# A change to a kernel

A Trainium2 kernel in raw Bass. Each change is traced through the code before it is run; then its result is given, and at the end why.

## The inputs

From the reference program:

~~~python
D_MODEL = 1024
BATCH = 1
SEQ = 256
DEPTH = 1
HEAD_DIM = 64
N_HEADS_MOBA = 8
N_HEADS_RWKV = 8
W_MOBA = N_HEADS_MOBA * HEAD_DIM
W_RWKV = N_HEADS_RWKV * HEAD_DIM
MOBA_BLOCK = 256
MOBA_TOPK = 3
Q_CHUNK = 32
NUM_BUCKETS = 32
MAX_DISTANCE = 1024
D_FF = 2816
DECAY_LORA = 64
AAA_LORA = 64
GATE_LORA = 160
RMS_EPS = 1e-6
GN_EPS = HEAD_DIM * 1e-5
IN_COLS = 3 * W_MOBA + 3 * W_RWKV + 2 * D_MODEL
kernel_name = "hybrid_moba_rwkv7_macaron"
_drawn_inputs = setup_inputs
def setup_inputs(seed: int = 0) -> dict:
    key = jax.random.key(seed)
    ks = iter(jax.random.split(key, 48))
    L, D = DEPTH, D_MODEL
    nrm = lambda shape, s: s * jax.random.normal(next(ks), shape, jnp.float32)
    uni = lambda shape, lo, hi: jax.random.uniform(next(ks), shape, jnp.float32, lo, hi)
    return {
        "x": jax.random.normal(next(ks), (BATCH, SEQ, D), jnp.float32),
        "rel_bias": nrm((NUM_BUCKETS, N_HEADS_MOBA), 0.1),
        "norm_ffn1": 1.0 + nrm((L, D), 0.05),
        "ffn1_gate": _dense(next(ks), (L, D, D_FF), D),
        "ffn1_up": _dense(next(ks), (L, D, D_FF), D),
        "ffn1_down": _dense(next(ks), (L, D_FF, D), D_FF),
        "norm_mix": 1.0 + nrm((L, D), 0.05),
        "w_in": _dense(next(ks), (L, D, IN_COLS), D),
        "mix_rkv": uni((L, 3, W_RWKV), 0.0, 1.0),
        "mix_wag": uni((L, 3, D), 0.0, 1.0),
        "w_lora_a": _dense(next(ks), (L, D, DECAY_LORA), D),
        "w_lora_b": _dense(next(ks), (L, DECAY_LORA, W_RWKV), DECAY_LORA, 0.1),
        "w0": uni((L, W_RWKV), -6.5, -1.5),
        "a_lora_a": _dense(next(ks), (L, D, AAA_LORA), D),
        "a_lora_b": _dense(next(ks), (L, AAA_LORA, W_RWKV), AAA_LORA, 0.1),
        "a0": nrm((L, W_RWKV), 0.1),
        "g_lora_a": _dense(next(ks), (L, D, GATE_LORA), D),
        "g_lora_b": _dense(next(ks), (L, GATE_LORA, W_RWKV), GATE_LORA),
        "k_k": 0.85 + nrm((L, W_RWKV), 0.05),
        "k_a": 1.0 + nrm((L, W_RWKV), 0.05),
        "r_k": nrm((L, N_HEADS_RWKV, HEAD_DIM), 0.1),
        "ln_x_w": 1.0 + nrm((L, W_RWKV), 0.05),
        "ln_x_b": nrm((L, W_RWKV), 0.02),
        "proj_a": _dense(next(ks), (L, W_MOBA, D), W_MOBA),
        "proj_b": _dense(next(ks), (L, W_RWKV, D), W_RWKV),
        "w_out": _dense(next(ks), (L, D, D), D),
        "norm_ffn2": 1.0 + nrm((L, D), 0.05),
        "ffn2_gate": _dense(next(ks), (L, D, D_FF), D),
        "ffn2_up": _dense(next(ks), (L, D, D_FF), D),
        "ffn2_down": _dense(next(ks), (L, D_FF, D), D_FF),
        "norm_final": 1.0 + nrm((D,), 0.05),
    }
def setup_inputs(seed=0):
    import zlib
    import numpy as np
    out = dict(_drawn_inputs(seed))
    spreads = {}
    factors = {'rel_bias': 6.669,
     'w_lora_a': 8.0,
     'w_lora_b': 8.0,
     'a_lora_a': 4.762,
     'a_lora_b': 4.783,
     'a0': 4.563,
     'k_k': 5.559,
     'k_a': 3.994,
     'ln_x_w': 4.118,
     'ln_x_b': 8.0,
     'norm_ffn2': 2.935}
    for name, (base, spread) in spreads.items():
        noise = np.random.default_rng([zlib.crc32(name.encode()), seed]).standard_normal(out[name].shape)
        drawn = base * np.exp(spread * noise) if base else spread * noise
        out[name] = __import__('jax').numpy.asarray(drawn.astype(out[name].dtype))
    for name, factor in factors.items():
        out[name] = (out[name] * factor).astype(out[name].dtype)
    return out
~~~

## The kernel

This version passes the check below. Parts that the changes do not touch are left out, as marked.

~~~python
from contextlib import ExitStack
import concourse.bass as bass
from concourse import mybir
import numpy as np
F32 = mybir.dt.float32
F32R = mybir.dt.float32r
ALU = mybir.AluOpType
ACT = mybir.ActivationFunctionType
P = 128
T = 256
D = 1024
KD = D // P
# ... lines 13 to 15 left out
H = 8
HD = 64
WM = H * HD
HT = WM // P
C = 64
NCH = T // C
# ... lines 22 to 57 left out
def shape_constants():
# ... lines 59 to 62 left out
    mats = {
        "ident": eye, "mean_d": np.full((P, P), 1.0 / D),
        "head_sum": i // HD == j // HD, "head_mean": (i // HD == j // HD) / HD,
# ... lines 66 to 69 left out
    inner = {"sui": a == b, "centre": (a == b) - 1.0 / HD, "low_a": a < b, "low_r": a <= b, "g2": (a // 2 == b // 2) & (a > b)}
# ... lines 71 to 83 left out
    c[:H, C_NEG:C_NEG + 384] = np.where(dist < 0, NEG, 0.0)[None, :]
    return c
SIGNALS = """
x_in0 x_in1 w0_mid w0_in w1_in vec_in first_in const_in gain1_in gain1_T gain1_ready vecT x_T x_loaded vec_ready
# ... lines 88 to 91 left out
lora_a_in lora_in lora_mix lora_sub lora_hi lora_lo lora_done pads_zero
mix_taken gate_sigmoid
tg_done tw_ready lora_sum tg_ready
z_done a_done g_done sig_w a_ready g_ready decay_ready
# ... lines 96 to 102 stand in the diff
st_done st_ready y_in y_done late_hi
sq_even sq_odd gained_y gvar gstd gscale gspread yb_ready yb_hi yb_lo
proj_a pa_in0 pa_in1 pa_hi pa_lo merged m_hi m_lo x_mix
final_T final_copied final_copied_act out_stored
""".split()
def trunk(nc, A, consts, out):
    bias_dram = nc.dram_tensor("bias_rows", (H, 16, 384), F32, kind="Internal").ap()
    with ExitStack() as ctx:
        def sb(name, shape, dt=F32, scope=ctx):
            return scope.enter_context(nc.sbuf_tensor(name, shape, dt))
        sg = {n: ctx.enter_context(nc.semaphore(n)) for n in SIGNALS}
        w_landed = [ctx.enter_context(nc.semaphore(f"w_landed{i}")) for i in range(2)]
        two = [ctx.enter_context(nc.psum_tensor(f"two{i}", [P, 2, 512], F32)) for i in range(4)]
        bank = [two[i // 2][:, i % 2] for i in range(8)]
# ... lines 117 to 125 left out
        bias_sb = sb("bias_sb", [H, 384])
        idle = sb("idle", [P, 74])
        def mat(name):
            return cst[:, CCOL[name]:CCOL[name] + P]
        def inner(name):
            return cst[:, KCOL[name]:KCOL[name] + C].unsqueeze(1).to_broadcast([P, 2 * HT, C])
        def inner4(name):
            return cst[:, KCOL[name]:KCOL[name] + C].unsqueeze(1).unsqueeze(1).to_broadcast([P, 2, HT, C])
# ... lines 134 to 137 left out
        def solved(c, s):
            return two[1 + c][:].rearrange("p J (j s t) -> p J j s t", j=HT, s=2)[:, :, :, s]
        ident = mat("ident")
        rstd2 = rstd[:, 0:T].unsqueeze(1).to_broadcast([P, 2, T])
        def v(name, i):
            return vec[:, VECS[name][0] + i:VECS[name][0] + i + 1]
        with ExitStack() as sc:
# ... lines 145 to 156 left out
            rel = sb("rel", [NB, H], scope=sc)
            tok = sb("tok", [P, 8], scope=sc)
        with ExitStack() as mix:
            def mb(name, shape, dt=F32, scope=mix):
                return sb(name, shape, dt, scope)
# ... lines 162 to 164 left out
            dec = mb("dec", [P, HT * NCH, C + 1])
            one = mb("one", [P, HT * NCH, C + 1])
            run = mb("run", [P, HT * NCH, C + 1])
            kkn = mb("kkn", [P, HT, T])
            tmp = mb("tmp", [P, HT, T])
            aa = mb("aa", [P, HT, T])
            AR = mb("AR", [P, 2, HT, T])
            kt = mb("kt", [P, HT, T])
            gg = mb("gg", [P, HT, T])
            gates = mb("gates", [P, 2 * KD, T])
            yahi = mb("yahi", [P, HT, T], F32R)
# ... lines 176 to 182 stand in the diff
            psi = dec[:].rearrange("p a b -> p (a b)")[:, 0:1024].rearrange("p (r J j n) -> p r J j n", r=2, J=2, j=HT)
            bc, kc = kkn, tmp
            flat = gates[:].rearrange("p m t -> p (m t)")
            rkv = flat[:, 0:3 * HT * (T + 1)].rearrange("p (m t) -> p m t", t=T + 1)
            sum_g, tg1 = flat[:, 3084:3598], flat[0:2 * (GL - P), 3600:3600 + T]
            flat = AR[:].rearrange("p a j t -> p (a j t)")
            sum_wa, flat_e = flat[:, 0:2 * (T + 1)], flat[:, 1040:1040 + T + 2]
            sum_e = flat_e[0:2 * (GL - P)]
            run_t = run[:, :, 1:C + 1]
# ... lines 192 to 198 stand in the diff
                flat = out_tok[:].rearrange("p a d -> p (a d)")
                s_g = flat[:, 0:KD * GL].rearrange("p (c n) -> p c n", c=KD)
                m_g = [flat[:, KD * GL:KD * GL + 4 * GL].rearrange("p (c n) -> p c n", c=4),
                       idec[:].rearrange("p a b -> p (a b)")[:, 0:4 * GL].rearrange("p (c n) -> p c n", c=4)]
                flat = x_tok[:].rearrange("p a d -> p (a d)")
                s_wa = flat[:, 0:KD * P].rearrange("p (c n) -> p c n", c=KD)
                m_wa = flat[:, KD * P:2 * KD * P].rearrange("p (c n) -> p c n", c=KD)
                flat = run[:].rearrange("p a b -> p (a b)")
                lwB, laB = flat[0:DL, 0:WM], flat[DL:DL + AL, 0:WM]
                flat = gg[:].rearrange("p j t -> p (j t)")
                lgB0, lgB1 = flat[:, 0:WM], flat[0:2 * (GL - P), WM:WM + 2 * P]
            tokens_scope = mix.enter_context(ExitStack())
            vt = mb("vt", [P, 2, 2, HT, C], scope=tokens_scope)
            AXX = mb("AXX", [P, 4, 2, HT, C], scope=tokens_scope)
            AX, X1 = AXX[:, 0:2], AXX[:, 2:4]
            with ExitStack() as sc:
                bias = mb("bias", [P, H, T], scope=sc)
                lg = mb("lg", [P, 2, 3 * P], scope=sc)
                pt = mb("pt", [P, 2, 3 * P], scope=sc)
                stat = mb("stat", [P, H, 8], scope=sc)
                qk = mb("qk", [P, 2 * HT, T], scope=sc)
                va = AXX[:].rearrange("p a J j t -> p a (J j t)")[:, 2:4]
            with ExitStack() as sc:
# ... lines 222 to 226 left out
                gs = mb("gs", [P, 2, 2 * H], scope=sc)
                BR = mb("BR", [P, 2, 2, 2, HT, C], scope=sc)
                RR, bct = BR[:, 0], BR[:, 1]
                kct = mb("kct", [P, 2, 2, HT, C], scope=sc)
                TT = vv[:].rearrange("p j t -> p (j t)").rearrange("p (J j s t) -> p s J j t", s=2, J=2, j=HT)
                TTs = vv[:].rearrange("p j t -> p (j t)").rearrange("p (J j a) -> p J j a", J=2, j=HT)
                IU = kkn[:].rearrange("p j t -> p (j t)").rearrange("p (s J j t) -> p s J j t", s=2, J=2, j=HT)
# ... lines 234 to 240 stand in the diff
                mg = mb("mg", [P, KD, T], scope=sc)
                mhi = mb("mhi", [P, KD, T], F32R, scope=sc)
                mlo = mb("mlo", [P, KD, T], F32R, scope=sc)
# ... lines 244 to 247 left out
        X_BANKS = (2, 3, 6, 7)
# ... lines 249 to 262 left out
        def vector_rows(engine, name, signal):
            (at, cols), src = VECS[name], A[name]
            flat = {1: "d -> d", 2: "l d -> (l d)", 3: "l a d -> (l a d)"}[len(src.shape)]
            src = (src if len(src.shape) == 1 else src.rearrange(flat)).rearrange("(c p) -> c p", p=P)
            engine.dma_start(vec_rows[at:at + cols, :], src).then_inc(signal, 16)
        block = ctx.enter_context(nc.Block())
        @block.sync
        def _(sp):
            def load(n, half, slot, src, kts=KD, first=0):
                if not isinstance(n, int) or n >= 2:
                    sp.wait_ge(sg["lo_ready"], n - 1)
                sp.dma_start(raw[slot][:, first:first + kts], src).then_inc(w_landed[slot], 16)
            xs = A["x"][0].rearrange("(j p) d -> p j d", p=P)
            sp.dma_start(cst[:, 0:C_FIRST], consts[:, 0:C_FIRST]).then_inc(sg["first_in"], 16)
# ... lines 277 to 279 left out
            for f, base, down in FFN:
# ... lines 281 to 306 left out
                if f == 0:
# ... lines 308 to 314 left out
                    with sp.Fori(0, 2 * D // W // 2) as i:
                        for s in range(2):
                            load(2 * i + N_GATE + s, None, s,
                                 w_in[:, :, bass.ds(i * (2 * W) + (6 * WM + s * W), W)])
# ... lines 319 to 341 left out
        def _(pool):
# ... lines 343 to 354 left out
                        nc.gpsimd.tensor_tensor(sqsum[:], sqsum[:], sq[:], ALU.add).then_inc(sg["sq_sum"], 1)
                if q != 2:
                    halves_sum(5 * q - 5 + pairs)
            def halves_sum(count):
# ... lines 359 to 364 stand in the diff
            pool.wait_ge(sg["multiplied"], 3)
            pool.dma_start(s_wa[:, :, 0:DL], lora_a[0]).then_inc(sg["lora_a_in"], 16)
            pool.wait_ge(sg["multiplied"], 4)
# ... lines 368 to 374 left out
            pool.dma_start(bias_dram, bias_sb[:].unsqueeze(1).to_broadcast([H, 16, 384])).then_inc(sg["bias_out"], 16)
# ... lines 376 to 405 left out
            for a in range(0, P, 16):
                pool.dma_start(bias[a:a + 16], bass.AP(bias_dram.tensor, P - 1 - a, [[383, 16], [384 * 16, H], [1, T]]))\
# ... lines 408 to 418 left out
            pool.wait_ge(sg["kk_spread"], 1)
# ... lines 420 to 457 left out
        def _(act):
# ... lines 459 to 477 left out
            def h_hi(q, j, dst):
# ... lines 479 to 485 left out
                for m in range(2):
                    src = x[:, 2 * j + m] if q else bank[X_BANKS[j]][:, m * T:(m + 1) * T]
                    last = nc.scalar.activation(dst[:, 2 * j + m], src, ACT.Identity, scale=v(GAINS[q], 2 * j + m))
                last.then_inc(sg["hhi_ready"], 1)
            def lora_part_hi(source, count, cols, src, ks_=slice(0, KD)):
                act.wait_ge(sg["lora_" + source], count)
                nc.scalar.activation(lora_whi[:, ks_, cols], src, ACT.Copy).then_inc(sg["lora_hi"], 1)
# ... lines 493 to 573 left out
            def by_key(h):
# ... lines 575 to 577 left out
                nc.scalar.activation(pt[:, h % 2], bank[3 if h == H - 1 else 2][:, 0:3 * P],
# ... lines 579 to 588 left out
            for j in range(HT):
                nc.scalar.activation(tmp[:, j], bank[2 + j // 2][:, (j % 2) * T:(j % 2 + 1) * T], ACT.Sigmoid,
# ... lines 591 to 601 left out
            nc.scalar.activation(dec[:, :, 1:C + 1], tmp[:].rearrange("p j (q c) -> p (j q) c", c=C), ACT.Exp,
                                 scale=-EXP_HALF).then_inc(sg["decay_ready"], 1)
            act.wait_ge(sg["pads_zero"], 10)
            nc.scalar.activation(idec[:, :, 1:C + 1], tmp[:].rearrange("p j (q c) -> p (j q) c", c=C), ACT.Exp,
                                 scale=EXP_HALF).then_inc(sg["decay_ready"], 1)
            for c in range(2, 6):
                hi_at(n + c + 2)
                if c == 4:
                    act.wait_ge(sg["k_mixed"], 1)
                    for j in range(HT):
                        nc.scalar.activation(kkn[:, j], k[:, j], ACT.Copy, scale=v("k_k", j)).then_inc(sg["kk_sq_in"], 1)
            for c in range(6, 12):
                hi_at(N_RKV + c + 2)
                if c == 7:
                    act.wait_ge(sg["kk_sq_in"], HT)
                    act.wait_ge(sg["decay_ready"], 2)
# ... lines 618 to 624 stand in the diff
                        nc.scalar.activation(gg[:, 2 * j:2 * j + 2],
                                             bank[4 + j][:].rearrange("p (m t) -> p m t", m=2),
                                             ACT.Copy).then_inc(sg["g_ready"], 1)
            weights_exp(0)
            weights_exp(1)
            for i in range(1, H + 1):
                if i % 2 == 0:
                    by_key(i - 2)
                    if i < H:
                        hi_at(N_RKV + 13 + i // 2)
                    by_key(i - 1)
                    if i == H:
# ... lines 637 to 639 left out
                if i in (2, 4, 5, 6):
                    k_ = {2: 0, 4: 1, 5: 2, 6: 3}[i]
                    act.wait_ge(sg["flip_done"], k_ + 1)
                    for par in range(2):
                        nc.scalar.activation((vt, AX, bct, kct)[k_][:, par], pairs((3, 5)[par]),
                                             ACT.Copy).then_inc(sg["flip_ready"], 1)
                if i % 2 == 0 and i < H:
# ... lines 647 to 665 left out
            def norm_square(J):
                act.wait_ge(sg["y_done"], 2 * J + 1)
                y0 = Y_BANKS[J]
                nc.scalar.activation(tokens(tmp, 0, J),
                                     two[y0 // 2][0:64, :, 0:HT * C].rearrange("p r (j t) -> p r j t", t=C),
# ... lines 671 to 714 left out
            nc.scalar.activation(ASa[:, 1], solved(1, 0), ACT.Copy).then_inc(sg["as_ready_act"], 1)
            nc.scalar.activation(ASx[:, 1], solved(1, 1), ACT.Copy).then_inc(sg["as_ready_act"], 1)
            late_hi(N_PROJ, 1)
            gate_sigmoid(5)
            act.wait_ge(sg["psi_done"], 1)
# ... lines 720 to 781 left out
        def _(dve):
            chain = [0]
            def link(ins):
                chain[0] += 1
                ins.then_inc(sg["dve_chain"], 1)
                dve.wait_ge(sg["dve_chain"], chain[0])
# ... lines 788 to 799 left out
            def gained_lo(q, j):
                dve.wait_ge(sg["hhi_ready"], 4 * q + j + 1)
                hh, hl = (hhi_m, hlo_m) if q == 1 else (hhi_f, hlo_f)
                for m in range(2):
                    src = x[:, 2 * j + m] if q else bank[X_BANKS[j]][:, m * T:(m + 1) * T]
# ... lines 805 to 815 left out
            def inverse_rms(q, cols=slice(0, T)):
                dve.wait_ge(sg["rms_ready"], q + 1)
                nc.vector.reciprocal(rstd[:, cols], rstd[:, cols]).then_inc(sg["rstd_ready"], 1)
# ... lines 819 to 924 left out
            nc.vector.reciprocal(tok[:, 6:8], tok[:, 6:8]).then_inc(sg["rstd_ready"], 1)
# ... lines 926 to 940 left out
            def lora_taken(b, done, dst):
                dve.wait_ge(sg["lora_done"], done)
                two_t = dst.rearrange("p (a t) -> p a t", a=2)
                link(nc.vector.tensor_tensor(two_t[:, :, 0:T], bank[b].rearrange("p (a t) -> p a t", a=2), rstd2, ALU.mult))
                nc.vector.tensor_tensor(dst[:, 0:T], dst[:, 0:T], dst[:, T:2 * T], ALU.add).then_inc(sg["lora_sum"], 1)
# ... lines 946 to 953 left out
            def take(c):
                dve.wait_ge(sg["multiplied"], N_RKV + c + 1)
                src = bank[c % 2 if c < 16 else 6 + c % 2][:].rearrange("p (m t) -> p m t", m=2)
                if c in (10, 11):
                    for j in range(2):
                        last = nc.vector.tensor_scalar(va[:, j, (c - 10) * W:(c - 9) * W], src[:, j],
                                                       rstd[:, T + j:T + j + 1], None, ALU.mult)
                elif c in (6, 7):
                    last = nc.vector.scalar_tensor_tensor(out=qk[:, 2 * (c - 6):2 * (c - 6) + 2], in0=src,
                                                          scalar=HD ** -0.5, in1=rstd2, op0=ALU.mult, op1=ALU.mult)
                else:
                    dst = (rkv[:, 2 * c:2 * c + 2, 1:T + 1] if c < 6 else qk[:, 2 * (c - 6):2 * (c - 6) + 2] if c < 10
                           else gates[:, 2 * (c - 12):2 * (c - 12) + 2])
                    last = nc.vector.tensor_tensor(dst, src, rstd2, ALU.mult)
                last.then_inc(sg["mix_taken"], 1)
            def shift_mix(which, dst, chunk, mixed=None):
                dve.wait_ge(sg["mix_taken"], chunk)
                src = rkv[:, which * HT:(which + 1) * HT]
                link(nc.vector.tensor_tensor(kt[:], src[:, :, 0:T], src[:, :, 1:T + 1], ALU.subtract))
                for j in range(HT):
                    last = nc.vector.scalar_tensor_tensor(out=dst[:, j], in0=kt[:, j], scalar=v("mix_rkv", which * HT + j),
                                                          in1=src[:, j, 1:T + 1], op0=ALU.mult, op1=ALU.add)
                if mixed is None:
                    link(last)
                else:
# ... lines 979 to 985 stand in the diff
                dve.wait_ge(sg["s_done"], i + 1)
                if i >= 2:
                    dve.wait_ge(sg["pt_done"], i - 1)
# ... lines 989 to 996 left out
                link(nc.vector.reduce_max(stat[:, i, 1:2], lg[:, i % 2, 2 * P:3 * P], mybir.AxisListType.X))
                nc.vector.tensor_scalar(stat[:, i, 2:4], stat[:, i, 0:2], -1.0, None,
                                        ALU.mult).then_inc(sg["negmax"], 1)
            def probabilities(i):
                dve.wait_ge(sg["exp_done"], 2 * i + 2)
                link(nc.vector.reciprocal(stat[:, i, 6:8], stat[:, i, 4:6]))
# ... lines 1003 to 1010 left out
            for c in range(12):
# ... lines 1012 to 1019 left out
                if c == 2:
                    dve.wait_ge(sg["decay_ready"], 1)
                    link(nc.vector.tensor_tensor_scan(run[:].rearrange("p a b -> p (a b)"),
# ... lines 1023 to 1027 left out
                if c == 4:
                    dve.wait_ge(sg["decay_ready"], 2)
                    link(nc.vector.tensor_tensor_scan(dec[:].rearrange("p a b -> p (a b)"),
# ... lines 1031 to 1035 left out
                if c == 6:
# ... lines 1037 to 1039 left out
                    link(last)
                    dve.wait_ge(sg["kk_sq_in"], HT)
                    link(nc.vector.scalar_tensor_tensor(out=k[:], in0=kt[:], scalar=1.0, in1=k[:],
                                                        op0=ALU.add, op1=ALU.mult))
                if c == 7:
                    link(nc.vector.tensor_tensor(AR[:, 1].rearrange("p j (q c) -> p (j q) c", c=C), view(r), run_t,
# ... lines 1046 to 1050 left out
                if c == 8:
# ... lines 1052 to 1054 left out
                    for b in range(2):
                        bs = slice(64 * b, 64 * b + 64)
                        eye = cst[bs, C_SUI:C_SUI + C].unsqueeze(1).to_broadcast([64, HT, C])
                        for q in (1, 2):
                            last = nc.vector.tensor_tensor(dpc[bs, q % 2 ^ b], eye,
                                                           ends[bs, q % 2, q // 2].to_broadcast([64, HT, C]), ALU.mult)
# ... lines 1061 to 1074 stand in the diff
                        nc.vector.tensor_tensor(k[:, 2 * j:2 * j + 2], vv[:, 2 * j:2 * j + 2], bank2(6 + j),
                                                ALU.mult).then_inc(sg["bonus_done"], 1)
                if c == 11:
                    probabilities(0)
                    probabilities(1)
                    dve.wait_ge(sg["kk_scaled"], 2)
                    link(nc.vector.tensor_tensor(aa[:], kkn[:], aa[:], ALU.mult))
            for i in range(1, H + 1):
# ... lines 1083 to 1086 left out
                if i % 2 == 0 and i < H:
                    logits(i)
                    logits(i + 1)
                if i == 1:
                    link(nc.vector.tensor_tensor(view(aa), view(aa), inv_run, ALU.mult))
                    nc.vector.scalar_tensor_tensor(out=AR[:, 0].rearrange("p j (q c) -> p (j q) c", c=C),
                                                   in0=view(kkn), scalar=-1.0, in1=run_before,
                                                   op0=ALU.mult, op1=ALU.mult).then_inc(sg["ab_ready"], 1)
                if i == 5:
                    dve.wait_ge(sg["bonus_done"], 2)
                    dve.wait_ge(sg["g_ready"], 2)
# ... lines 1098 to 1101 left out
                if i == H:
# ... lines 1103 to 1106 left out
                if i % 2 == 0 and i < H:
                    probabilities(i)
                    probabilities(i + 1)
                if i % 2 == 0 and i < H:
# ... lines 1111 to 1113 left out
            def norm_gain(J):
# ... lines 1115 to 1117 left out
                nc.vector.tensor_tensor(tokens(yy, 0, J),
                                        two[y0 // 2][0:64, :, 0:HT * C].rearrange("p r (j t) -> p r j t", t=C),
# ... lines 1120 to 1125 left out
            def norm_scale(J):
                dve.wait_ge(sg["gstd"], J + 1)
                link(nc.vector.reciprocal(gs[:, J, H:2 * H], gs[:, J, 0:H]))
                nc.vector.tensor_copy(gx[:].rearrange("p j (a n) -> p (j a) n", a=2),
                                      gs[:, J, H:2 * H].unsqueeze(2).to_broadcast([P, H, HD])).then_inc(sg["gscale"], 1)
# ... lines 1131 to 1169 left out
            for s in range(2):
                nc.vector.tensor_copy((ASa, ASx)[s][:, 0], solved(0, s)).then_inc(sg["as_ready"], 1)
# ... lines 1172 to 1176 left out
            def read_add(J, c):
                for par in range(2):
                    hs, x_ = slice(64 * par, 64 * par + 64), c ^ par
                    own = AR[hs, 1, :, (2 * J + c) * C:(2 * J + c + 1) * C]
                    src = bank[4 + x_][hs, 0:HT * C].rearrange("p (j t) -> p j t", t=C) if J and c else read(x_)[hs, :, 0]
                    nc.vector.tensor_tensor(rhf[hs, x_, J], src, own, ALU.add).then_inc(sg["rh_ready"], 1)
# ... lines 1183 to 1193 left out
            dve.wait_ge(sg["psi_done"], 1)
# ... lines 1195 to 1273 left out
        def _(pe):
            mm = nc.tensor.matmul
            def part(dst, lhsT, rhs, start=False):
                return mm(dst, lhsT, rhs, start=start, stop=True, skip_group_check=True)
# ... lines 1278 to 1309 left out
            def first_chunk(n):
                s = n % 2
                for pair in range(4):
# ... lines 1313 to 1324 left out
                    for m in range(2):
                        for c in (2 * pair, 2 * pair + 1):
                            dst, cols = bank[s][:, m * T:(m + 1) * T], slice(m * P, (m + 1) * P)
# ... lines 1328 to 1331 left out
            def ffn(f, base, down, q):
# ... lines 1333 to 1338 left out
                if f == 0:
# ... lines 1340 to 1344 left out
                    nc.tensor.transpose(bank[5][:, 0:NVEC], vec_rows[:], ident[0:NVEC, 0:NVEC]).then_inc(sg["vecT"], 1)
# ... lines 1346 to 1387 left out
            pe.wait_ge(sg["first_in"], 16)
            pe.wait_ge(sg["gain1_in"], 16)
            nc.tensor.transpose(bank[5][:, 0:KD], vec_rows[0:KD], ident[0:KD, 0:KD]).then_inc(sg["gain1_T"], 1)
# ... lines 1391 to 1405 left out
            def lora_tile(t, ks):
                cols = slice(t * P, (t + 1) * P)
                for k_ in ks:
                    if t == 0 and k_ % 2 == 0:
                        pe.wait_ge(sg["hlo_ready"], 4 + k_ // 2 + 1)
                    dst = bank[5 + t // 2][:, (t % 2) * T:(t % 2 + 1) * T]
                    part(dst, lora_whi[:, k_, cols], hlo_m[:, k_], k_ == 0 and t % 2 == 0)
                    part(dst, lora_wlo[:, k_, cols], hhi_m[:, k_])
                    last = part(dst, lora_whi[:, k_, cols], hhi_m[:, k_])
# ... lines 1415 to 1440 left out
            product(1, 1)
            with pe.Fori(2, 6, 2) as c:
                product(c, 0)
# ... lines 1444 to 1461 stand in the diff
            pe.wait_ge(sg["a_ready"], HT)
            pe.wait_ge(sg["tg_ready"], 2)
            head_sums(bank[2], tmp).then_inc(sg["kk_ss"], 1)
# ... lines 1465 to 1472 left out
            def scores(p):
                if p == 0:
                    pe.wait_ge(sg["bonus_done"], 2)
                    pe.wait_ge(sg["mix_taken"], 10)
                    pe.wait_ge(sg["g_ready"], 2)
# ... lines 1478 to 1485 left out
            def by_key(h):
                pe.wait_ge(sg["prob_ready"], 2 * (h + 1))
                if h == H - 1:
                    pe.wait_ge(sg["flip_ready"], 8)
                elif h >= 1:
                    pe.wait_ge(sg["pt_ready"], h)
                b = bank[3 if h == H - 1 else 2]
                nc.tensor.transpose(b[:, 0:P], lg[:, h % 2, 2 * P:3 * P], ident)
                nc.tensor.transpose(b[:, P:2 * P], lg[:, h % 2, 0:P], ident)
                nc.tensor.transpose(b[:, 2 * P:3 * P], lg[:, h % 2, P:2 * P], ident).then_inc(sg["pt_done"], 1)
            def attended(p):
# ... lines 1497 to 1501 left out
                for b in range(2):
                    h = 2 * p + b
                    part(bank[4][64 * b:64 * b + 64, 0:T], va[:, 0, h * HD:(h + 1) * HD], pt[:, b, 0:T], True)
                for b in range(2):
                    h = 2 * p + b
                    last = part(bank[4][64 * b:64 * b + 64, P:T], va[:, 1, h * HD:(h + 1) * HD], pt[:, b, T:3 * P])
                last.then_inc(sg["pv_done"], 1)
            for c in range(10, 12):
                pe.wait_ge(sg["lo_ready"], N_RKV + c + 1)
                pe.wait_ge(sg["mix_taken"], c - 1)
                for j in range(2):
                    ts = slice(j * P, (j + 1) * P)
                    dst = bank[c % 2][:, j * T:(j + 1) * T]
                    for k_ in range(KD):
                        mm(dst, hlo_m[:, k_, ts], whi[c % 2][:, k_], start=k_ == 0, stop=False)
                        mm(dst, hhi_m[:, k_, ts], wlo[c % 2][:, k_], start=False, stop=False)
                        last = mm(dst, hhi_m[:, k_, ts], whi[c % 2][:, k_], start=False, stop=k_ == KD - 1)
# ... lines 1519 to 1525 stand in the diff
                    last.then_inc(sg["rk_spread"], 1)
            def halves(i):
                return slice(64 * i, 64 * i + 64)
            def cells():
                for J in range(2):
                    for j in range(HT):
                        for par in range(2):
                            for c in range(2):
                                yield J, j, par, c, slice((2 * J + c) * C, (2 * J + c + 1) * C)
            def spot(b, half, J, j):
                return bank[b][halves(half), (J * HT + j) * C:(J * HT + j + 1) * C]
# ... lines 1537 to 1546 left out
            def gate_part(count):
                for _ in range(count):
                    c, piece = 16 + gate_pieces[0] // 16, gate_pieces[0] % 16
                    gate_pieces[0] += 1
                    m, k_, s = piece // KD, piece % KD, c % 2
                    if piece == 0:
                        pe.wait_ge(sg["lo_ready"], N_RKV + c + 1)
                        if c >= 18:
                            pe.wait_ge(sg["mix_taken"], c - 1)
                    last = three(bank[6 + s][:, m * T:(m + 1) * T], s, k_, slice(m * P, (m + 1) * P),
                                 hhi_m[:, k_], hlo_m[:, k_], k_ == 0, k_ == KD - 1)
                    if piece == 15:
                        last.then_inc(sg["multiplied"], 1)
            def two_blocks(dst, src, J, j, rows):
                at = (J * HT + j) * C
                return nc.tensor.transpose(dst[:, at:at + C], src, cst[rows, C_SUI:C_SUI + C])
            def centred():
                for J, j, par, c, cols in cells():
                    last = part(spot((3, 5)[par], c ^ par, J, j), vv[halves(par), j, cols],
                                cst[halves(par), KCOL["centre"]:KCOL["centre"] + C], J + j == 0)
                last.then_inc(sg["flip_done"], 1)
            def by_token(k_, src):
                pe.wait_ge(sg["flip_ready"], 2 * k_)
# ... lines 1570 to 1573 left out
                last.then_inc(sg["flip_done"], 1)
            scores(0)
            for i in range(1, H + 1):
                half_unit(12 + (i - 1) // 2, (i - 1) % 2)
                if i % 2 == 0:
                    by_key(i - 2)
                    if i < H:
# ... lines 1581 to 1595 left out
            pe.wait_ge(sg["logits"], 2 * H)
            gate_part(1)
            def norm_var(J):
                pe.wait_ge(sg["sq_even"], J + 1)
                pe.wait_ge(sg["sq_odd"], 2 * J + 2)
                for j in range(HT):
                    last = part(bank[NORM_BANKS[J]][:, 2 * j:2 * j + 2], tmp[:, j, J * P:(J + 1) * P],
                                mat("head_mean")[:, 0:P:HD], j == 0)
                last.then_inc(sg["gvar"], 1)
            def norm_spread(J):
                pe.wait_ge(sg["gscale"], J + 1)
                for j in range(HT):
                    last = nc.tensor.transpose(bank[NORM_BANKS[J]][:, j * P:(j + 1) * P], gx[:, j], ident)
                last.then_inc(sg["gspread"], 1)
            pe.wait_ge(sg["mix_taken"], 16)
            for J, j, par, c, cols in cells():
                last = part(spot(par, c, J, j), aa[halves(par), j, cols], AR[halves(par), 0, j, cols], J + j == 0)
            last.then_inc(sg["na_done"], 1)
            attended(3)
            pe.wait_ge(sg["flip_ready"], 8)
            pe.wait_ge(sg["pt_ready"], H)
            for J, j, par, c, cols in cells():
                last = part(spot(2 + par, c, J, j), AR[halves(par), 0, j, cols], aa[halves(par), j, cols], J + j == 0)
            last.then_inc(sg["tt_done"], 1)
            gate_part(5)
            pe.wait_ge(sg["ya_lo"], HT)
# ... lines 1622 to 1628 stand in the diff
                    if J_ == J:
# ... lines 1630 to 1636 stand in the diff
                    pe.wait_ge(sg["kk_raw"], 4)
                else:
                    pe.wait_ge(sg["x_ready"], lev)
                    pe.wait_ge(sg["x_ready_act"], lev)
                for J in range(2):
                    for j in range(HT):
                        for c in range(2):
                            last = two_blocks(bank[2 + c], TTs[halves(c), J, j], J, j, halves(c))
                last.then_inc(sg["t_done"], 1)
                if lev == 0:
                    gate_part(1)
                    pe.wait_ge(sg["n_ready"], 2)
                for J, j, par, c, cols in cells():
                    last = part(spot(c, par, J, j), NA[halves(c), par, J, j], TT[halves(c), par, J, j], J + j == 0)
                last.then_inc(sg["u_done"], 1)
                gate_part(4 if lev in (0, 4) else 5)
# ... lines 1653 to 1656 left out
                for J, j, par, c, cols in cells():
                    new, old = IU[halves(par), c, J, j], G[halves(par), c, J, j]
                    lhs, rhs = (old, new) if lev < 4 else (new, old)
                    last = part(spot(4 + par, c, J, j), lhs, rhs, J + j == 0)
                last.then_inc(sg["x_done"], 1)
                if lev < 4:
                    gate_part((4, 3, 3, 3)[lev])
            pe.wait_ge(sg["kk_ready"], 2)
            for J, j, par, c, cols in cells():
                x_ = c ^ par
                last = part(spot(x_, c, J, j), KK[halves(x_), J, par, j, 0:C], vt[halves(x_), par, J, j], J + j == 0)
            last.then_inc(sg["x1_done"], 1)
            gate_part(4)
# ... lines 1670 to 1673 left out
            for J, j, par, c, cols in cells():
                x_ = c ^ par
                last = part(bank[2 + 2 * c + J][halves(x_), j * P:(j + 1) * P], G[halves(c), par, J, j],
                            AXX[halves(c), par:3 + x_:2 + x_ - par, J, j], j == 0)
            last.then_inc(sg["as_done"], 1)
            gate_part(4)
# ... lines 1680 to 1690 stand in the diff
                new = (b, half) not in seen
                seen.add((b, half))
                return new
# ... lines 1694 to 1709 stand in the diff
                return psi[halves(b), b, 0, j] if q == 1 else state[halves(b), q - 2, j]
            def state_product(q):
                if q > 1:
                    pe.wait_ge(sg["st_ready"], 2 * (q - 1))
                for j in range(HT):
                    for b in range(2):
                        last = part(bank[2 + b][halves(b), j * C:(j + 1) * C], phi[halves(b), q % 2 ^ b, j],
# ... lines 1717 to 1722 left out
            def y_spot(x_, half, J, j):
                return bank[Y_BANKS[J] + x_][halves(half), j * C:(j + 1) * C]
            def y_inside(J_):
                for J, j, par, c, cols in cells():
                    if J == J_:
                        x_ = c ^ par
                        part(y_spot(x_, par, J, j), ASx[halves(x_), c, J, j], RR[halves(x_), par, J, j], j == 0)
                        last = part(y_spot(x_, par, J, j), vt[halves(x_), par, J, j], KK[halves(x_), J, par, j, C:2 * C])
                last.then_inc(sg["y_in"], 1)
            def y_state(q):
# ... lines 1733 to 1736 left out
                for j in range(HT):
                    for b in range(2):
                        last = part(y_spot(q % 2 ^ b, b, q // 2, j), start_of(q, b, j), rhf[halves(b), q % 2 ^ b, q // 2, j])
# ... lines 1740 to 1744 left out
            gate_part(2)
# ... lines 1746 to 1838 left out
~~~

## The check

Each version is built for the chip and then run in the instruction-level simulator with its race detector on. The run must end, and the outputs must be finite and agree with the reference within bounds. A version can fail by a data race, a semaphore race, a deadlock, NaN or inf, wrong values, a read of memory that it has not written, or a refusal by the build. The simulator fills memory that was never written with NaN and refuses most reads of bytes that still belong to an earlier tile.

## Change 1, to the kernel above

~~~diff
--- before.py
+++ after.py
@@ -96,7 +96,7 @@
 dve_chain k_mixed kk_sq_in kk_sq kk_ss kk_norm kk_inv kk_spread kk_scaled rkk_ready rk_spread bonus_done
 ab_ready kc_ready
 s_done logits negmax exp_done prob_ready pt_done pt_ready pv_done ya_hi ya_lo
-flip_done flip_ready
+flip_done flip_ready pick_ready
 na_done tt_done r_done kt_done n_masked n_ready tt_masked tt_eye nr_raw kk_raw nr_ready kk_ready
 u_done t_done iu_ready g_ready2 x_done x_ready x_ready_act x1_done x1_ready x1_ready_act
 as_done as_ready as_ready_act phi_done phi_ready psi_done psi_ready psi_ready_act rh_done rh_ready
@@ -176,7 +176,7 @@
             yalo = mb("yalo", [P, HT, T], F32R)
             hhi_m = mb("hhi_m", [P, KD, T], F32R)
             hlo_m = mb("hlo_m", [P, KD, T], F32R)
-            ks = mb("ks", [P, 32])
+            pick = mb("pick", [P, P])
             inv_run = dec[:, :, 1:C + 1]
             dpc = one[:].rearrange("p a b -> p (a b)")[:, 0:512].rearrange("p (r j n) -> p r j n", r=2, j=HT)
             phi = run[:].rearrange("p a b -> p (a b)")[:, 0:512].rearrange("p (r j n) -> p r j n", r=2, j=HT)
@@ -192,7 +192,7 @@
             run_before = run[:, :, 0:C]
             run_end = run[:, :, C:C + 1]
             with ExitStack() as sc:
-                mb("pad_lora", [P, 48], scope=sc)
+                mb("pad_lora", [P, 16], scope=sc)
                 lora_whi = mb("lora_whi", [P, KD, 5 * P], F32R, scope=sc)
                 lora_wlo = mb("lora_wlo", [P, KD, 5 * P], F32R, scope=sc)
                 idec = mb("idec", [P, HT * NCH, C + 1], scope=sc)
@@ -234,7 +234,6 @@
                 ASa, ASx, rhf = TT, IU, G
             tokens_scope.close()
             with ExitStack() as sc:
-                mb("pad_y", [P, 32], scope=sc)
                 ybhi = mb("ybhi", [P, HT, T], F32R, scope=sc)
                 yblo = mb("yblo", [P, HT, T], F32R, scope=sc)
                 pa = mb("pa", [P, 2, 2, T], scope=sc)
@@ -359,6 +358,12 @@
                 pool.wait_ge(sg["sq_sum"], count)
                 nc.gpsimd.tensor_tensor(sqsum[:, 0], sqsum[:, 0], sqsum[:, 1], ALU.add).then_inc(sg["sq_sum"], 1)
             lora_a = [A[name][0].rearrange("(c p) n -> p c n", p=P) for name in ("w_lora_a", "a_lora_a", "g_lora_a")]
+            pool.wait_ge(sg["first_in"], 16)
+            for a in range(0, P, 32):
+                for h in range(2):
+                    one_hot = ident[a:a + 32, a + 16 * h:a + 16 * h + 1].to_broadcast([32, HD])
+                    nc.gpsimd.tensor_copy(pick[a:a + 32, h * HD:(h + 1) * HD], one_hot).then_inc(sg["pick_ready"], 1)
+            pool.wait_ge(sg["pick_ready"], 8)
             pool.wait_ge(sg["multiplied"], 1)
             nc.gpsimd.memset(lora_whi[:, :, 4 * P + 64:5 * P].bitcast(F32), 0.0).then_inc(sg["pads_zero"], 1)
             nc.gpsimd.memset(lora_wlo[:, :, 4 * P + 64:5 * P].bitcast(F32), 0.0).then_inc(sg["pads_zero"], 1)
@@ -618,7 +623,7 @@
                     nc.scalar.activation(tmp[:], kkn[:], ACT.Square).then_inc(sg["kk_sq"], 1)
                 if c == 8:
                     act.wait_ge(sg["kk_ss"], 1)
-                    nc.scalar.activation(ks[:, 0:16], bank[2][:, 0:16], ACT.Sqrt).then_inc(sg["kk_norm"], 1)
+                    nc.scalar.activation(tmp[:, 0], bank[2][:, 0:T], ACT.Sqrt).then_inc(sg["kk_norm"], 1)
                 if c == 9:
                     act.wait_ge(sg["g_done"], 1)
                     for j in range(2):
@@ -979,7 +984,6 @@
                     last.then_inc(mixed, 1)
                     dve.wait_ge(mixed, 1)
             view = lambda t: t[:].rearrange("p j (q c) -> p (j q) c", c=C)
-            wide = lambda t: t[:].rearrange("p j (q c) -> p (j q) c", c=HD)
             bank2 = lambda i: bank[i][:].rearrange("p (m t) -> p m t", m=2)
             def logits(i):
                 dve.wait_ge(sg["bias_in"], 8 * 16)
@@ -1061,14 +1065,12 @@
                     last.then_inc(sg["ab_ready"], 1)
                 if c == 9:
                     dve.wait_ge(sg["kk_norm"], 1)
-                    link(nc.vector.tensor_scalar(ks[:, 0:16], ks[:, 0:16], 1e-12, None, ALU.max))
-                    link(nc.vector.reciprocal(ks[:, 16:32], ks[:, 0:16]))
-                    nc.vector.tensor_copy(wide(tmp), ks[:, 16:32].unsqueeze(2).to_broadcast([P, 16, HD]))\
-                        .then_inc(sg["kk_inv"], 1)
+                    link(nc.vector.tensor_scalar(tmp[:, 0], tmp[:, 0], 1e-12, None, ALU.max))
+                    nc.vector.reciprocal(tmp[:, 1], tmp[:, 0]).then_inc(sg["kk_inv"], 1)
                 if c == 10:
                     dve.wait_ge(sg["kk_spread"], 1)
                     for j in range(2):
-                        nc.vector.tensor_tensor(kkn[:, 2 * j:2 * j + 2], kkn[:, 2 * j:2 * j + 2], bank2(2 + j),
+                        nc.vector.tensor_tensor(kkn[:, 2 * j:2 * j + 2], kkn[:, 2 * j:2 * j + 2], two[1 + j][:, :, 0:T],
                                                 ALU.mult).then_inc(sg["kk_scaled"], 1)
                     dve.wait_ge(sg["rk_spread"], 1)
                     for j in range(2):
@@ -1444,18 +1446,15 @@
                 product(c + 1, 1)
             product(6, 0)
             product(7, 1)
+            def strip(j):
+                return slice(32 * j, 32 * j + 32)
             def head_sums(dst, src):
-                for J in range(2):
-                    for j in range(HT):
-                        last = part(dst[:, J * H + 2 * j:J * H + 2 * j + 2], src[:, j, J * P:(J + 1) * P],
-                                    mat("head_sum")[:, 0:P:HD], J + j == 0)
+                for j in range(HT):
+                    last = part(dst[strip(j), 0:T], mat("head_sum")[:, HD - 16:HD + 16], src[:, j], True)
                 return last
             def spread(b, src):
-                flat = src[:].rearrange("p j t -> p (j t)")
-                for J in range(2):
-                    for j in range(HT):
-                        last = nc.tensor.transpose(bank[b + j // 2][:, (j % 2) * T + J * P:(j % 2) * T + (J + 1) * P],
-                                                   flat[:, J * WM + j * P:J * WM + (j + 1) * P], ident)
+                for j in range(HT):
+                    last = part(bank[b + j][:, 0:T], pick[strip(j)], src[strip(j)], True)
                 return last
             product(8, 0)
             pe.wait_ge(sg["kk_sq"], 1)
@@ -1519,7 +1518,9 @@
                 last.then_inc(sg["multiplied"], 1)
                 if c == 10:
                     pe.wait_ge(sg["kk_inv"], 1)
-                    spread(2, tmp).then_inc(sg["kk_spread"], 1)
+                    pe.wait_ge(sg["g_ready"], 2)
+                    pe.wait_ge(sg["pick_ready"], 8)
+                    spread(2, tmp[:, 1]).then_inc(sg["kk_spread"], 1)
                     pe.wait_ge(sg["rkk_ready"], 1)
                     for j in range(HT):
                         last = part(bank[6 + j // 2][:, (j % 2) * T:(j % 2 + 1) * T], mat("head_sum"), r[:, j], j % 2 == 0)
@@ -1622,7 +1623,6 @@
             for J, j, par, c, cols in cells():
                 last = part(spot(4 + par, c ^ par, J, j), aa[halves(par), j, cols], AR[halves(par), 1, j, cols], J + j == 0)
             last.then_inc(sg["r_done"], 1)
-            gate_part(2)
             for J in range(2):
                 pe.wait_ge((sg["n_masked"], sg["tt_masked"])[J], 2)
                 for J_, j, par, c, cols in cells():
@@ -1630,7 +1630,7 @@
                         last = part(bank[2 * J + par][halves(c ^ par), j * P:(j + 1) * P], kt[halves(par), j, cols],
                                     AR[halves(par), :, j, cols], j == 0)
                 last.then_inc(sg["kt_done"], 1)
-            gate_part(3)
+            gate_part(5)
             for lev in range(5):
                 if lev == 0:
                     pe.wait_ge(sg["tt_eye"], 2)
@@ -1680,11 +1680,12 @@
             pe.wait_ge(sg["as_ready"], 1)
             pe.wait_ge(sg["as_ready_act"], 1)
             pe.wait_ge(sg["nr_ready"], 2)
-            for J, j, par, c, cols in cells():
-                x_ = c ^ par
-                if 2 * J + c in (1, 2):
-                    last = part(bank[x_][halves(par), j * P:(j + 1) * P], ASa[halves(x_), c, J, j],
-                                BR[halves(x_), :, par, J, j], j == 0)
+            for j in range(HT):
+                for c in range(2):
+                    for par in range(2):
+                        x_ = c ^ par
+                        last = part(bank[x_][halves(par), j * P:(j + 1) * P], ASa[halves(x_), c, 1 - c, j],
+                                    BR[halves(x_), :, par, 1 - c, j], j == 0)
             last.then_inc(sg["phi_done"], 1)
             gate_part(3)
             def fresh(seen, b, half):
@@ -1694,16 +1695,21 @@
             pe.wait_ge(sg["as_ready"], 2)
             pe.wait_ge(sg["as_ready_act"], 2)
             seen = set()
-            for J, j, par, c, cols in cells():
+            def state_input(J, j, par, c):
                 x_ = c ^ par
-                if 2 * J + c < NCH - 1:
-                    part(spot(2 + x_, par, J, j), bct[halves(x_), par, J, j], ASx[halves(x_), c, J, j], fresh(seen, x_, par))
-                    last = part(spot(2 + x_, par, J, j), kct[halves(x_), par, J, j], vt[halves(x_), par, J, j])
-            last.then_inc(sg["psi_done"], 1)
+                part(spot(2 + x_, par, J, j), bct[halves(x_), par, J, j], ASx[halves(x_), c, J, j], fresh(seen, x_, par))
+                return part(spot(2 + x_, par, J, j), kct[halves(x_), par, J, j], vt[halves(x_), par, J, j])
             for j in range(HT):
+                for par in range(2):
+                    for c in range(2):
+                        state_input(0, j, par, c)
+            for j in range(HT):
+                for par in range(2):
+                    psi_last = state_input(1, j, par, 0)
                 for par in range(2):
                     last = part(bank[5 - par][halves(par), j * C:(j + 1) * C], ASa[halves(1 - par), 1, 1, j],
                                 RR[halves(1 - par), par, 1, j], j == 0)
+            psi_last.then_inc(sg["psi_done"], 1)
             last.then_inc(sg["rh_done"], 1)
             gate_part(3)
             def start_of(q, b, j):
~~~

### Trace

1. Hunks in order.
 - SIGNALS gains `pick_ready`.
 - `ks` [P,32] becomes `pick` [P,P].
 - `pad_lora` goes from 48 to 16 columns.
 - `pad_y` is removed.
 - Pool builds `pick` from `ident` in eight copies.
 - ACT takes `Sqrt` of `bank[2][:, 0:T]` into `tmp[:, 0]`.
 - `wide` is removed.
 - DVE clamps and inverts in `tmp[:, 0]` and `tmp[:, 1]`, then scales `kkn` from banks 2 to 5.
 - `head_sums` and `spread` become strip matmuls.
 - PE adds waits on `g_ready` and `pick_ready`.
 - `gate_part(2)` merges into a later `gate_part(5)`.
 - The phi loops are reordered.
 - The psi products are reordered and interleaved with the rh products.

2. Contents of `pick`. For a=0, h=0 the source is `ident[0:32, 0:1]`, with its one in row 0; for h=1 it is column 16, row 16. For a=64 the ones are in rows 64 and 80; for a=96, rows 96 and 112. Four strips times two 64-column halves fill all 128×128 cells, so nothing is left NaN. Each copy is an SBUF-to-SBUF Pool copy of 32 partitions, starting at 0, 32, 64 or 96, with a broadcast free dimension. Does `first_in` cover `ident`? Of the loads, PE waits only for `first_in` and `gain1_in` before its first use of `ident[0:KD, 0:KD]`, so the 128-column block starts inside the first load; C_FIRST itself is in a left-out line.

3. `pick_ready`. Eight increments of 1 come from Pool alone. Pool and PE both wait for 8, the total, so no partial set can satisfy either wait. Pool's wait on `first_in` depends only on an SP DMA issued at the start, so no cycle arises.

4. Does `head_sums` agree with `pick`? `head_sum[:, 48:80]` has columns 48..63 of head 0 and 64..79 of head 1. Each strip j therefore gets 16 rows of head 2j's sum, then 16 rows of head 2j+1's, at every token. Rows 32j and 32j+16 are exactly those chosen by `pick[strip(j)]`, whose halves send them to output rows 0..63 and 64..127. The values equal the former token transposes.

5. PSUM legality. `head_sums` writes four 32-partition outputs of bank 2, each with start=True. The Trainium skill's PSUM page limits a clear to the quadrants written, so no strip disturbs another, and column tiles may share a bank. `spread` has K=32 at row offsets 0, 32, 64 and 96, all legal tile positions. Different row tiles of one tiling mode must not write one bank × quadrant without synchronization between them, and these go to banks 2, 3, 4 and 5 separately. The closing facts are `bank[b + j]` and one start per bank.

6. Who still reads those banks? ACT reads bank 2 after `kk_ss`; the chain `kk_norm` to `kk_inv` then precedes `spread`. Banks 4 and 5 hold g until ACT's two copies to `gg`. The new `pe.wait_ge(sg["g_ready"], 2)` is their full count. ACT reaches c=9 after `kk_ss`, and its `hi_at` for chunk 11 needs nothing later than PE's chunk 10 product, which is already issued. No deadlock follows.

7. `tmp` lifetime. Sqrt overwrites `tmp[:, 0]` only after `kk_ss`, which sits on the last matmul reading `tmp`. Matmuls complete in program order by the skill's TensorE page. `link` orders the clamp before the reciprocal, and `kk_inv` orders the reciprocal before `spread`. The reuse as `kc` follows Pool's `kk_spread` wait, signalled by the j=3 matmul, after the three earlier readers.

8. `two[1 + j][:, :, 0:T]` gives banks 2,3 for j=0 and 4,5 for j=1, shaped [P,2,T] like the `kkn` slice. Only one DVE input is PSUM. `scores(0)` waits for `bonus_done` 2, whose instructions follow both scalings on DVE's strict FIFO, so later writes to banks 4 and 5 are behind those reads.

9. Gate pieces. Printed counts before the moved pair are 1+5=6, so pieces 6 and 7 move. The later counts are 3, then 9+8+8+8+4 over the levels, then 4, 4, 3, 3, 2. With the two moved pieces the sum is 64, four chunks of 16, so no count is missing. Pieces 6 and 7 contain neither piece 0 (wait) nor piece 15 (increment). The move changes no semaphore.

10. Phi. The old filter 2J+c in (1,2) selects (0,1) and (1,0), which is J=1-c. For bank x_ and half par, c is fixed, so exactly one j=0 start opens that region, followed by j=1..3 on disjoint columns. Row half x_ always goes to bank x_, so different row tiles never meet in a bank.

11. Psi. J=0 covers c=0 and 1; J=1 covers c=0; these are the three old cells. `fresh` first sees (0,0), (1,0), (1,1), (0,1), one start per bank and half, with bct before kct at every spot. The rh writes use banks 5 and 4. The waits for 2 on `as_ready` and `as_ready_act` come before, so both `solved` copies out of banks 2 to 5 are finished.
 `psi_last` ends as J=1, j=3, par=1, the last psi matmul; two rh matmuls follow it into other banks. Its late `then_inc` still marks the psi product's completion. `rh_done` remains on the final rh instruction.

12. Overlays. After the base of the token scope, `ybhi` now covers `vt` exactly (4096 bytes), `yblo` covers AX and `pa` covers X1. Formerly each was 128 bytes higher and spilled into the next, so `pa` no longer touches bytes beyond AXX. The first 128 bytes of X1 become `pa`'s, whose remaining extent already needed X1 dead. Lora buffers move 128 bytes down against the token scope; only bytes at the whi/wlo boundary change owner there.

13. Early write of `pick`. Pool writes it before `multiplied` reaches 1, whereas `ks` was first written at ACT's c=8. `mix` is opened after the earlier `sc` scope closes, so `pick` might share bytes with live FFN buffers. Lines 145 to 156 and 162 to 164, which set both sizes, are left out. The neighbouring `lora_whi` is also written by Pool during the first FFN, and it lies just above `pick`; this suggests that the area is clear but does not prove it for the lower 512 bytes.

14. Space grows by 256 bytes in the lora and y scopes and by 384 in the others; the total cannot be formed. No printed line still uses `ks` from the old buffer or `wide`.

15. No certain fault appears. The riskiest new accesses are the early `pick` write, not fully closed by printed lines, and `spread` into banks 4 and 5, closed by `pe.wait_ge(sg["g_ready"], 2)`. The forecast is a pass, with an overlay race on `pick` as the main residual risk.

Verdict before the run: it passes the check (chance of passing: 76 in 100).

### Result

The version passed the check.

## Why change 1 passed

A near version failed with a data race:

~~~text
RaceCondition: Serialization hazard (Pool instruction with Q7 core 0 writing SBUF partitions 32-47 then Pool instruction with Q7 core 2 writing SBUF partitions 32-47): the earlier instruction is Pool instruction #8 and engine Pool is only synchronized with Pool instructions through #4 when the current instruction issues; two Q7 cores both reading, or both writing, the same 16 SBUF partitions at the same time can corrupt data and hang the Pool engine (seen on trn2 hardware). Make the Pool engine wait for the earlier instruction's completion before it issues the current one.
Earlier instruction:
[cut]
~~~

From that version to this one:

~~~diff
--- before.py
+++ after.py
@@ -364,4 +364,5 @@
                     one_hot = ident[a:a + 32, a + 16 * h:a + 16 * h + 1].to_broadcast([32, HD])
                     nc.gpsimd.tensor_copy(pick[a:a + 32, h * HD:(h + 1) * HD], one_hot).then_inc(sg["pick_ready"], 1)
+            pool.wait_ge(sg["pick_ready"], 8)
             pool.wait_ge(sg["multiplied"], 1)
             nc.gpsimd.memset(lora_whi[:, :, 4 * P + 64:5 * P].bitcast(F32), 0.0).then_inc(sg["pads_zero"], 1)
@@ -984,5 +985,4 @@
                     dve.wait_ge(mixed, 1)
             view = lambda t: t[:].rearrange("p j (q c) -> p (j q) c", c=C)
-            wide = lambda t: t[:].rearrange("p j (q c) -> p (j q) c", c=HD)
             bank2 = lambda i: bank[i][:].rearrange("p (m t) -> p m t", m=2)
             def logits(i):
~~~

The easiest place to break was the handover from the eight `pick` copies to Pool's next instruction. The copies start at partitions 0, 32, 64 and 96, each over 32 partitions, and Pool counts its Q7 cores from the operand's start. So for `a = 32` core 0 writes partitions 32-47. The following `nc.gpsimd.memset(lora_whi[...])` starts at 0, where core 2 owns 32-47. The rule comes from the message: two cores may not both read, or both write, the same 16 partitions at once, and Pool must wait for the earlier instruction first. The Trainium skill's GPSIMD page supplies the basis: consecutive Pool instructions are no barrier between cores.

The near version lacks `pool.wait_ge(sg["pick_ready"], 8)`. Its message names core 0 and then core 2 writing 32-47, with #8 as the earlier instruction and Pool synchronized only through #4. The pair is likely an `a = 32` copy and that memset. `pool.wait_ge(sg["multiplied"], 1)` says nothing of Pool's own copies. With 8, the total of the increments, every copy has completed before the memset issues. Among themselves, copies of different `a` touch disjoint partitions, and the two of one `a` use the same cores.

The trace in hindsight. The forecast was right, but no step tested the Q7 hazard. Step 3 recorded that "Pool and PE both wait for 8" and treated it only as a semaphore count; that wait is what orders the copies before the memset. Step 12 is false in "only bytes at the whi/wlo boundary change owner there": `pad_lora` shrinks from 192 to 64 bytes, so bytes 64 to 191 of that scope pass to `lora_whi`, and the `lora_wlo`/`idec` boundary and the end of `idec` move down by 128 too. Step 2 on C_FIRST, step 6 on `hi_at`, step 7 on `kc` and step 13 on the lower 512 bytes rested on left-out lines; the pass settles these doubts for the simulator, not for a chip.

To carry over. When a change adds Pool instructions that start at partitions other than 0, list for each the core that serves each group of 16 partitions, counted from the start. Check that Pool waits for their completion before a later Pool instruction reads the partitions that they read, or writes the partitions that they write, through other cores.
